# A change to a kernel

A Trainium2 kernel in Tile for eight cores. Each change is traced through the code before it is run; then its result is given, and at the end why.

## The inputs

From the reference program:

~~~python
D_MODEL = 1024
BATCH = 1
SEQ = 2048
DEPTH = 1
GRID_W = 64
CTX_LEN = 256
N_FOURIER_GROUPS = 4
FOURIER_GROUP_DIM = 128
FOURIER_WIDTH = N_FOURIER_GROUPS * FOURIER_GROUP_DIM
NA_HEADS = 8
HEAD_DIM = 64
NA_WIDTH = NA_HEADS * HEAD_DIM
IN_WIDTH = FOURIER_WIDTH + 3 * NA_WIDTH
WIN_ROWS = 8
WIN_COLS = 16
N_BRANCHES = 2
D_FF = 4 * D_MODEL
ROPE_THETA = 10000.0
NORM_EPS = 1e-6
N_MOD = 6
kernel_name = "hybrid_fourier_natten_dit_block"
_drawn_inputs = setup_float32
def setup_float32(seed: int = 0) -> dict:
    key = jax.random.key(0)
    ks = jax.random.split(key, 20)
    nrm = lambda k, shape, s: jax.random.normal(k, shape, jnp.float32) * s
    return {
        "x": nrm(ks[0], (BATCH, SEQ, D_MODEL), 1.0),
        "c": nrm(ks[1], (BATCH, D_MODEL), 1.0),
        "ctx": nrm(ks[2], (BATCH, CTX_LEN, D_MODEL), 1.0),
        "c_ctx": nrm(ks[3], (D_MODEL,), 1.0),
        "w_ada": nrm(ks[4], (DEPTH, D_MODEL, N_MOD * D_MODEL), D_MODEL ** -0.5),
        "b_ada": nrm(ks[5], (DEPTH, N_MOD * D_MODEL), 0.02),
        "norm1_g": 1.0 + nrm(ks[6], (DEPTH, D_MODEL), 0.02),
        "norm2_g": 1.0 + nrm(ks[7], (DEPTH, D_MODEL), 0.02),
        "w_in": nrm(ks[8], (DEPTH, D_MODEL, IN_WIDTH), D_MODEL ** -0.5),
        "q_norm_g": 1.0 + nrm(ks[9], (DEPTH, HEAD_DIM), 0.02),
        "k_norm_g": 1.0 + nrm(ks[10], (DEPTH, HEAD_DIM), 0.02),
        "rpb": nrm(ks[11], (DEPTH, NA_HEADS, 2 * WIN_ROWS - 1, 2 * WIN_COLS - 1), 0.1),
        "w_branch_gate": nrm(ks[12], (DEPTH, D_MODEL, N_BRANCHES * D_MODEL), D_MODEL ** -0.5),
        "w_fourier_out": nrm(ks[13], (DEPTH, FOURIER_WIDTH, D_MODEL), FOURIER_WIDTH ** -0.5),
        "w_attn_out": nrm(ks[14], (DEPTH, NA_WIDTH, D_MODEL), NA_WIDTH ** -0.5),
        "w_out": nrm(ks[15], (DEPTH, D_MODEL, D_MODEL), D_MODEL ** -0.5),
        "w_mlp1": nrm(ks[16], (DEPTH, D_MODEL, D_FF), D_MODEL ** -0.5),
        "w_mlp2": nrm(ks[17], (DEPTH, D_FF, D_MODEL), D_FF ** -0.5),
    }
def setup_float32(seed=0):
    import zlib
    import numpy as np
    out = dict(_drawn_inputs(seed))
    spreads = {}
    factors = {'norm1_g': 8.0, 'norm2_g': 3.38, 'q_norm_g': 8.0, 'k_norm_g': 8.0, 'rpb': 8.0}
    for name, (base, spread) in spreads.items():
        noise = np.random.default_rng([zlib.crc32(name.encode()), seed]).standard_normal(out[name].shape)
        drawn = base * np.exp(spread * noise) if base else spread * noise
        out[name] = __import__('jax').numpy.asarray(drawn.astype(out[name].dtype))
    for name, factor in factors.items():
        out[name] = (out[name] * factor).astype(out[name].dtype)
    return out
def setup_inputs():
    return {k: jnp.asarray(v).astype(jnp.bfloat16) for k, v in setup_float32(0).items()}
~~~

## The kernel

This version passes the check below.

~~~python
import numpy as np
import concourse.bass as bass
from concourse import mybir
BF = mybir.dt.bfloat16
F16 = mybir.dt.float16
F32 = mybir.dt.float32
ALU = mybir.AluOpType
AF = mybir.ActivationFunctionType
KB = 1024
GROUPS = [list(range(8))]
ENGINES = {getattr(mybir.EngineType, e) for e in ("PE", "SP", "Pool", "DVE", "Activation")}
def input_shard_spec():
    eight = ("core_a", "core_b", "hbm")
    return {
        "ctx": (None, eight, None),
        "rpb": (None, eight, None, None),
    }
def _tables():
    p = np.arange(128)
    ident = np.eye(128, dtype=np.float16)
    block = (p[:, None] // 16 == p[None, :] // 16).astype(np.float16)
    d = np.arange(128)[:, None]
    rt = np.concatenate(
        [np.cos(2 * np.pi * d * np.arange(65)[None] / 128), np.sin(2 * np.pi * d * np.arange(1, 64)[None] / 128)], 1
    ) / 16.0
    ones = np.ones((128, 128), np.float16)
    q, key = p, np.arange(64)
    c = q % 64
    a = q // 64
    cs = np.clip(c - 8, 0, 48)
    col_ok = (key[None] >= cs[:, None]) & (key[None] < cs[:, None] + 16)
    colmask = np.where(col_ok, 0.0, -30000.0)
    rho = np.arange(9)
    row_ok = (rho[None] >= a[:, None]) & (rho[None] < a[:, None] + 8)
    inner = np.where(row_ok[:, :, None] & col_ok[:, None, :], 0.0, -30000.0).reshape(128, 576)
    consts = np.concatenate([ident, block, rt, ones], 1).astype(np.float16)
    masks = np.concatenate([colmask, inner], 1).astype(np.float16)
    loc = 2 * p[:, None] + np.arange(2)[None]
    n = (loc // 128 * 1024 + loc % 128)[:, None, :] + 128 * np.arange(8)[None, :, None]
    k = 128 * np.arange(8)[:, None] + np.arange(128)[None]
    ang = 2 * np.pi * ((n[None, :, :, :, None] * k[:, None, None, None, :]) % 2048) / 2048
    cs_t = (np.stack([np.cos(ang), np.sin(ang)], 4) / 32.0).reshape(8, 128, 4096).astype(np.float16)
    i = p % 16
    freq = 10000.0 ** (-(2.0 * i) / 32.0)
    rope = np.zeros((8, 128, 2, 68), np.float16)
    for r in range(8):
        ang = freq[:, None] * np.concatenate([2 * r + np.array([0, 1, 16, 17]), np.arange(64)])[None]
        rope[r, :, 0], rope[r, :, 1] = np.cos(ang), np.sin(ang)
    flip = np.zeros((128, 128), np.float16)
    flip[p, a * 64 + 63 - c] = 1.0
    return consts, masks, cs_t, rope, flip
def kernel(tc, ins, outs):
    nc = tc.nc
    consts_np, masks_np, cs_np, rope_np, flip_np = _tables()
    t_consts = nc.inline_tensor(consts_np, name="t_consts")
    t_masks = nc.inline_tensor(masks_np, name="t_masks")
    t_cs = nc.inline_tensor(cs_np, name="t_cs")
    t_rope = nc.inline_tensor(rope_np, name="t_rope")
    t_flip = nc.inline_tensor(flip_np, name="t_flip")
    w_in = ins["w_in"][0].rearrange("(k p) n -> p k n", p=128)
    w_gate = ins["w_branch_gate"][0].rearrange("(k p) n -> p k n", p=128)
    w_fo = ins["w_fourier_out"][0].rearrange("(k p) n -> p k n", p=128)
    w_ao = ins["w_attn_out"][0].rearrange("(k p) n -> p k n", p=128)
    w_out = ins["w_out"][0].rearrange("(k p) n -> p k n", p=128)
    w_1 = ins["w_mlp1"][0].rearrange("(k p) n -> p k n", p=128)
    w_2 = ins["w_mlp2"][0].rearrange("(k p) n -> p k n", p=128)
    w_ada = ins["w_ada"][0].rearrange("(p k) n -> p k n", k=8)
    b_ada = ins["b_ada"]
    out = outs[0][0].rearrange("(t r p) n -> p r t n", r=8, t=2)
    with (
        tc.sbuf_pool(name="sb", bufs=1) as pool,
        tc.psum_pool(name="ps", bufs=1) as pp,
        tc.tile_pool(name="dr", bufs=1, space=bass.MemoryType.DRAM) as dpool,
        tc.manual_schedule(engines=ENGINES),
    ):
        cnt = [0]
        def S(name, shape, dt, off):
            cnt[0] += 1
            return pool.tile(shape, dt, name=f"{name}_{cnt[0]}", offset=int(off * KB))
        def mm(shape, dt=F32):
            return pp.tile(shape, dt, name="mm", tag="mm", bufs=3)
        def big(shape, dt=F32):
            return pp.tile(shape, dt, name="big", tag="big", bufs=2)
        def aux(shape, dt=F32):
            return pp.tile(shape, dt, name="aux", tag="aux", bufs=1)
        def after(inst, other, why):
            tc.add_manual_dep(
                inst.ins, other.ins.name,
                mybir.DependencyInfo(mybir.DependencyClass.Sync, mybir.DependencyReason.DATA), reason=why,
            )
        chain = []
        def load(dst, src, behind=None):
            d = nc.sync.dma_start(out=dst, in_=src)
            if behind is not None:
                after(d, behind, "the exchange goes first")
            elif len(chain) >= 2:
                after(d, chain[-2], "short DMA queue")
            chain.append(d)
            return d
        xt = S("xt", [128, 2, 1024], BF, 160)
        hxT = S("hxT", [128, 8, 288], F16, 164)
        qT = S("qT", [128, 8, 256], F16, 168.5)
        kT = S("kT", [128, 8, 288], F16, 172.5)
        vT = S("vT", [64, 8, 288], F16, 177)
        th = S("th", [128, 16, 256], F16, 181.5)
        cst = S("cst", [128, 512], F16, 189.5)
        ident, block, rtab, ones = (cst[:, 128 * i : 128 * i + 128] for i in range(4))
        msk = S("msk", [128, 640], F16, 190.5)
        colmask, inner = msk[:, 0:64], msk[:, 64:640]
        yrecv = S("yrecv", [128, 2, 8, 64], F16, 59)
        pall = S("pall", [128, 8, 2, 512], F16, 112)
        sm = 62.0
        ad1 = S("ad1", [128, 4], F32, sm)
        ad1all = S("ad1all", [128, 8, 2, 2], F32, sm + 0.125)
        ad2 = S("ad2", [128, 4], F32, sm + 0.25)
        ad2all = S("ad2all", [128, 4, 8], F32, sm + 0.375)
        sT = S("sT", [128, 8, 2], F16, sm + 0.5)
        gn = S("gn", [128, 64], F32, sm + 0.8125)
        gqk = S("gqk", [128, 16], F32, sm + 0.625)
        modA = S("modA", [128, 16], F32, sm + 0.6875)
        st = S("st", [128, 16], F32, sm + 0.75)
        cT = S("cT", [128, 2, 8], BF, sm + 1.125)
        cE = S("cE", [128, 2, 8], F32, sm + 1.1875)
        epsb = S("epsb", [128, 2], F32, sm + 1.25)
        nmx = S("nmx", [128, 16], F32, sm + 1.3125)
        rsum = S("rsum", [128, 32], F32, sm + 1.375)
        gn_r = S("gn_r", [64, 128], BF, sm + 1.5)
        gq_r = S("gq_r", [8, 16], BF, sm + 1.75)
        nc.scalar.dma_start(out=cT[:, 0], in_=ins["c"][0].rearrange("(p k) -> p k", k=8))
        nc.scalar.dma_start(out=cT[:, 1], in_=ins["c_ctx"].rearrange("(p k) -> p k", k=8))
        nc.scalar.preload_act_table_set("natural_log_exp_and_others")
        pid = nc.sync.partition_id()
        wad1 = S("wad1", [128, 8, 256], BF, 64)
        nc.sync.dma_start(out=xt[:, 0], in_=ins["x"][0][bass.ds(pid * 128, 128)])
        nc.sync.dma_start(out=wad1[:], in_=w_ada[:, :, bass.ds(pid * 256, 256)])
        nc.sync.dma_start(out=xt[:, 1], in_=ins["x"][0][bass.ds(pid * 128 + 1024, 128)])
        ct = S("ct", [32, 1024], BF, 128)
        rp = S("rp", [15, 128], BF, 56)
        rps = S("rps", [15, 31], BF, 56.25)
        nc.scalar.dma_start(out=ct[:], in_=ins["ctx"][0])
        nc.scalar.dma_start(out=cst[:], in_=t_consts[:, :])
        nc.gpsimd.dma_start(out=gq_r[0:4], in_=ins["q_norm_g"][0].rearrange("(j i) -> j i", j=4))
        nc.gpsimd.dma_start(out=gq_r[4:8], in_=ins["k_norm_g"][0].rearrange("(j i) -> j i", j=4))
        nc.gpsimd.dma_start(out=gn_r[0:8], in_=ins["norm1_g"][0].rearrange("(r c) -> r c", r=8))
        nc.gpsimd.dma_start(out=gn_r[8:16], in_=ins["norm2_g"][0].rearrange("(r c) -> r c", r=8))
        nc.gpsimd.dma_start(out=gn_r[16:64], in_=b_ada[0].rearrange("(r c) -> r c", r=48))
        nc.gpsimd.memset(qT[64:128], 0.0)
        nc.gpsimd.memset(kT[64:128], 0.0)
        win = {}
        for idx, g in enumerate((2, 1, 3, 0)):
            win[g] = S("win", [128, 8, 512], BF, 8 * idx)
        chain.append(nc.sync.dma_start(out=win[2][:, 4:8], in_=w_in[:, 4:8, 1024:1536]))
        rope = S("rope", [128, 2, 68], F16, 157)
        nc.sync.dma_start(out=rope[:], in_=t_rope[bass.ds(pid, 1)][0])
        nc.sync.dma_start(out=rps[:], in_=ins["rpb"][0, 0])
        zero = S("zero", [128, 512], F16, 133)
        nc.vector.memset(zero[:], 0.0)
        pk = [big([128, 2, 512]) for _ in range(2)]
        def warm(n, first=False):
            for i in range(n):
                for j in range(4):
                    if first and i == 0 or n > 1 or j == i % 4:
                        nc.tensor.matmul(
                            pk[j // 2][:, j % 2], lhsT=zero[:, 0:128], rhs=zero[:], start=first and i == 0, stop=False
                        )
        warm(2, first=True)
        nc.vector.memset(epsb[:, 0:1], 1e-6)
        nc.vector.memset(epsb[:, 1:2], 64e-6)
        with tc.collective(
            replica_groups=GROUPS,
            shared_outs=[ad1all[:], ad2all[:], kT[0:64], vT[:], qT[0:64], pall[:], yrecv[:]],
            sems=7,
        ) as cc:
            s_ad1, s_ad2, s_k, s_q, s_v, s_p, s_y = cc.sems
            nc.scalar.activation(out=cE[:], in_=cT[:], func=AF.Exp, scale=-1.0)
            nc.vector.tensor_scalar(out=cE[:], in0=cE[:], scalar1=1.0, scalar2=None, op0=ALU.add)
            nc.vector.reciprocal(out=cE[:], in_=cE[:])
            nc.vector.tensor_tensor(
                out=sT[:].rearrange("p k c -> p c k"), in0=cE[:], in1=cT[:], op=ALU.mult
            )
            pa = aux([128, 4])
            for m in range(2):
                o = pa[:, 2 * m : 2 * m + 2]
                for k in range(8):
                    nc.tensor.matmul(
                        o, lhsT=wad1[:, k, 128 * m : 128 * m + 128], rhs=sT[:, k], start=k == 0, stop=k == 7
                    )
            nc.vector.tensor_copy(ad1[:], pa[:])
            n = cc.remote_dma_broadcast_einops(
                ad1all[:].rearrange("p r m c -> p r (m c)"), ad1[:], remote_sem=s_ad1, repeat="R p f -> S p R f"
            )
            first = cc.last_trigger
            cc.wait_inc(s_ad1, n, acquire=[ad1all[:]])
            load(win[2][:, 0:4], w_in[:, 0:4, 1024:1536], behind=first)
            load(win[1][:], w_in[:, :, 512:1024])
            load(win[3][:], w_in[:, :, 1536:2048])
            rpd = dpool.tile([15, 128], BF, name="rpd")
            nc.gpsimd.memset(rp[:], 0.0)
            nc.gpsimd.tensor_copy(rp[:, 48:79], rps[:])
            nc.sync.dma_start(out=rpd[:], in_=rp[:])
            load(win[0][:], w_in[:, :, 0:512])
            flip = S("flip", [128, 128], F16, 56.5)
            nc.sync.dma_start(out=flip[:], in_=t_flip[:, :])
            nc.sync.dma_start(out=msk[:], in_=t_masks[:, :])
            tbf = S("tbf", [128, 14, 64], BF, 57)
            for a in range(2):
                src = bass.AP(rpd[:].tensor, rpd[:].offset + (1 - a) * 128, [[1, 64], [128, 14], [1, 64]])
                nc.sync.dma_start(out=tbf[64 * a : 64 * a + 64], in_=src)
            wg = [S("wg", [128, 8, 512], BF, off) for off in (64, 72, 80, 88)]
            load(wg[0][:], w_gate[:, :, 0:512])
            grep = S("grep", [8, 8, 16], BF, 61)
            nc.vector.tensor_copy(grep[:], gq_r[:].unsqueeze(1).to_broadcast([8, 8, 16]))
            pg = aux([128, 72])
            nc.tensor.matmul(pg[:, 0:64], lhsT=gn_r[:], rhs=ident[0:64, 0:64], start=True, stop=True)
            nc.tensor.matmul(
                pg[:, 64:72], lhsT=grep[:].rearrange("p a b -> p (a b)"), rhs=ident[0:8, 0:8], start=True, stop=True
            )
            sq = S("sq", [128, 1024], F16, 130)
            sqx = S("sqx", [128, 1024], F16, 136)
            xh = S("xh", [128, 2, 1024], F16, 132)
            ch = S("ch", [32, 1024], F16, 138)
            nc.scalar.activation(out=sq[:], in_=xt[:, 0], func=AF.Square, accum_out=st[:, 0:1])
            nc.vector.tensor_tensor_reduce(
                out=sqx[:], in0=xt[:, 1], in1=xt[:, 1], scale=1.0, scalar=0.0, op0=ALU.mult, op1=ALU.add,
                accum_out=st[:, 1:2],
            )
            nc.scalar.activation(out=sq[0:32], in_=ct[:], func=AF.Square, accum_out=st[0:32, 2:3])
            nc.vector.tensor_copy(gn[:], pg[:, 0:64])
            for a, b, pn in ((0, 2, 128), (2, 3, 32)):
                nc.scalar.activation(
                    out=st[0:pn, a:b], in_=st[0:pn, a:b], func=AF.Ln, scale=1.0 / 1024, bias=epsb[0:pn, 0:1]
                )
                nc.scalar.activation(out=st[0:pn, a:b], in_=st[0:pn, a:b], func=AF.Exp, scale=-0.5)
            for t in range(2):
                nc.vector.tensor_scalar(
                    out=xh[:, t], in0=xt[:, t], scalar1=st[:, t : t + 1], scalar2=None, op0=ALU.mult
                )
            nc.vector.tensor_scalar(out=ch[:], in0=ct[:], scalar1=st[0:32, 2:3], scalar2=None, op0=ALU.mult)
            px = [mm([128, 4, 256], F16) for _ in range(2)]
            pc = mm([128, 8, 32], F16)
            for t in range(2):
                for k in range(8):
                    nc.tensor.transpose(
                        px[k // 4][:, k % 4, 128 * t : 128 * t + 128], xh[:, t, 128 * k : 128 * k + 128], ident
                    )
            for k in range(8):
                nc.tensor.transpose(pc[:, k], ch[:, 128 * k : 128 * k + 128], ident[0:32, 0:32])
            wperm, tabs = {}, {}
            def permute(g, ks):
                for k in ks:
                    nc.vector.tensor_copy(
                        wperm[g][:, k].rearrange("p j h i -> p h j i"),
                        win[g][:, k].rearrange("p (h j i) -> p h j i", h=8, j=4),
                    )
            for g, off in ((2, 32), (1, 40)):
                wperm[g] = S("wperm", [128, 8, 4, 8, 16], BF, off)
            permute(2, range(4, 8))
            shf = ad1all[:, 0:4].rearrange("p r m c -> p (r m) c")
            scl = ad1all[:, 4:8].rearrange("p r m c -> p (r m) c")
            adl = ad1all[:].rearrange("p r m c -> p (r m) c")
            nc.vector.tensor_tensor(
                out=adl, in0=adl, in1=gn[:, 16:32].unsqueeze(2).to_broadcast([128, 16, 2]), op=ALU.add
            )
            for c in range(2):
                nc.vector.scalar_tensor_tensor(
                    out=modA[:, 8 * c : 8 * c + 8], in0=scl[:, :, c], scalar=1.0, in1=gn[:, 0:8],
                    op0=ALU.add, op1=ALU.mult,
                )
            hc = S("hc", [128, 8, 32], F32, 140)
            nc.vector.tensor_tensor(
                out=hc[:], in0=pc[:], in1=modA[:, 8:16].unsqueeze(2).to_broadcast([128, 8, 32]), op=ALU.mult
            )
            nc.vector.tensor_tensor(
                out=hxT[:, :, 256:288], in0=hc[:], in1=shf[:, :, 1:2].to_broadcast([128, 8, 32]), op=ALU.add
            )
            for k in range(4):
                nc.vector.tensor_scalar(
                    out=hxT[:, k, 0:256], in0=px[0][:, k], scalar1=modA[:, k : k + 1], scalar2=shf[:, k, 0:1],
                    op0=ALU.mult, op1=ALU.add,
                )
                nc.scalar.activation(
                    out=hxT[:, 4 + k, 0:256], in_=px[1][:, k], func=AF.Identity, scale=modA[:, 4 + k : 5 + k],
                    bias=shf[:, 4 + k, 0:1],
                )
            permute(2, range(4))
            nc.vector.tensor_copy(gqk[:, 0:4], pg[:, 64:68])
            nc.vector.tensor_scalar(out=gqk[:, 4:8], in0=pg[:, 68:72], scalar1=8.0, scalar2=None, op0=ALU.mult)
            nc.vector.tensor_scalar(out=gqk[:, 8:16], in0=gqk[:, 0:8], scalar1=-1.0, scalar2=None, op0=ALU.mult)
            permute(1, range(8))
            pat = "R (S i) j c -> S (i j) R c"
            def tables(w):
                T0 = S("T0", [128, 4, 256], F16, 48 + 4 * w)
                T1 = S("T1", [128, 4, 256], F16, 50 + 4 * w)
                for a in range(2):
                    for T, jj, src, neg in ((T0, 0, 0, 0), (T0, 1, 1, 1), (T1, 0, 1, 0), (T1, 1, 0, 0)):
                        j = 2 * a + jj
                        if a:
                            angle = rope[:, src, 4:68].unsqueeze(1).to_broadcast([128, 4, 64])
                        else:
                            angle = rope[:, src, 0:4].unsqueeze(2).to_broadcast([128, 4, 64])
                        o = T[:, j].rearrange("p (r c) -> p r c", r=4)
                        gain = gqk[:, 8 * neg + 4 * w + j : 8 * neg + 4 * w + j + 1]
                        if w:
                            nc.scalar.activation(out=o, in_=angle, func=AF.Copy, scale=gain)
                        else:
                            nc.gpsimd.tensor_scalar(out=o, in0=angle, scalar1=gain, scalar2=None, op0=ALU.mult)
                tabs[w] = (T0, T1)
            tables(1)
            tables(0)
            vr = S("vr", [128, 4, 288], F16, 150)
            def project_v(j):
                ps = mm([128, 288])
                for k in range(8):
                    nc.tensor.matmul(
                        ps[:], lhsT=win[3][:, k].rearrange("p (q j) -> p j q", j=4)[:, j], rhs=hxT[:, k],
                        start=k == 0, stop=k == 7,
                    )
                nc.scalar.copy(vr[:, j], ps[:])
                if j == 3:
                    n = cc.remote_dma_broadcast_einops(vT[:], vr[:], remote_sem=s_v, rearrange=pat)
                    cc.wait_inc(s_v, n, acquire=[vT[:]])
            def project(w, g):
                nt = 288 if w else 256
                raw = S("raw", [128, 4, nt], F16, 128 if w else 130.5)
                sqk = S("sqk", [128, 4, nt], BF, 133 if w else 135.5)
                wp = wperm[g][:].rearrange("p k j h i -> p k j (h i)")
                if w:
                    for k in (4, 5, 6, 7, 0, 1, 2, 3):
                        for j in range(4):
                            nc.tensor.matmul(
                                pk[j // 2][:, j % 2, 0:nt], lhsT=wp[:, k, j], rhs=hxT[:, k, 0:nt],
                                start=False, stop=k == 3,
                            )
                    for h in range(2):
                        rh = raw[:, 2 * h : 2 * h + 2]
                        nc.scalar.copy(rh, pk[h][:, :, 0:nt])
                        nc.vector.tensor_tensor(out=sqk[:, 2 * h : 2 * h + 2], in0=rh, in1=rh, op=ALU.mult)
                    return raw, sqk, nt
                for j in range(4):
                    ps = mm([128, nt])
                    for k in range(8):
                        nc.tensor.matmul(ps[:], lhsT=wp[:, k, j], rhs=hxT[:, k, 0:nt], start=k == 0, stop=k == 7)
                    nc.scalar.copy(raw[:, j], ps[:])
                    if j == 0:
                        rotate(1, *kp)
                    nc.vector.tensor_tensor(out=sqk[:, j], in0=raw[:, j], in1=raw[:, j], op=ALU.mult)
                return raw, sqk, nt
            def rotate(w, raw, sqk, nt):
                pss = aux([128, nt])
                for j in range(4):
                    nc.tensor.matmul(pss[:], lhsT=block, rhs=sqk[:, j], start=j == 0, stop=j == 3)
                lnv = S("lnv", [128, nt], F32, 138)
                rst = S("rst", [128, nt], F16, 139.25 if w else 140)
                nc.scalar.activation(out=lnv[:], in_=pss[:], func=AF.Ln, bias=epsb[:, 1:2])
                nc.scalar.activation(out=rst[:], in_=lnv[:], func=AF.Exp, scale=-0.5)
                T0, T1 = tabs[w]
                ro = S("ro", [128, 2, 2, nt], F16, 141 if w else 143.5)
                for hf, T in ((0, T0), (1, T1)):
                    m0 = S("m0", [128, 4, 256], F16, 146 + 2 * hf)
                    nc.vector.tensor_tensor(out=m0[:], in0=raw[:, :, 0:256], in1=T[:], op=ALU.mult)
                    mv = m0[:].rearrange("p (a b) t -> p a b t", b=2)
                    nc.vector.tensor_tensor(out=ro[:, :, hf, 0:256], in0=mv[:, :, 0], in1=mv[:, :, 1], op=ALU.add)
                if w:
                    for j in range(4):
                        nc.vector.tensor_scalar(
                            out=ro[:, j // 2, j % 2, 256:288], in0=raw[:, j, 256:288],
                            scalar1=gqk[:, 4 + j : 5 + j], scalar2=None, op0=ALU.mult,
                        )
                rv = ro[:].rearrange("p a b t -> p (a b) t")
                nc.vector.tensor_tensor(
                    out=rv, in0=rv, in1=rst[:].unsqueeze(1).to_broadcast([128, 4, nt]), op=ALU.mult
                )
                if w:
                    n = cc.remote_dma_broadcast_einops(kT[0:64], rv, remote_sem=s_k, rearrange=pat)
                    cc.wait_inc(s_k, n, acquire=[kT[0:64]])
                else:
                    n = cc.remote_dma_broadcast_einops(qT[0:64], rv, remote_sem=s_q, rearrange=pat)
                    cc.wait_inc(s_q, n, acquire=[qT[0:64]])
            fT = S("fT", [128, 4, 256], F16, 152.5)
            def four(g):
                ps = mm([128, 256])
                for k in range(8):
                    nc.tensor.matmul(
                        ps[:], lhsT=win[0][:, k, 128 * g : 128 * g + 128], rhs=hxT[:, k, 0:256],
                        start=k == 0, stop=k == 7,
                    )
                nc.scalar.copy(fT[:, g], ps[:])
            def gate(m):
                ps = mm([128, 256])
                for k in range(8):
                    nc.tensor.matmul(
                        ps[:], lhsT=wg[m // 4][:, k, 128 * (m % 4) : 128 * (m % 4) + 128], rhs=hxT[:, k, 0:256],
                        start=k == 0, stop=k == 7,
                    )
                nc.scalar.activation(out=th[:, m], in_=ps[:], func=AF.Tanh, scale=0.5)
            bE = {}
            bI = S("bI", [128, 832], F16, 0)
            def bias_tables():
                ptb = big([128, 2, 8, 64])
                for h in range(2):
                    nc.tensor.matmul(
                        ptb[:, h, 0:7].rearrange("p a b -> p (a b)"), lhsT=flip[:],
                        rhs=tbf[:, 7 * h : 7 * h + 7].rearrange("p a b -> p (a b)"), start=True, stop=True,
                    )
                tb = S("tb", [128, 14, 64], F16, 20)
                nc.scalar.copy(tb[:].rearrange("p (h a) b -> p h a b", h=2), ptb[:, :, 0:7])
                for e, (t, i0) in enumerate(((0, 6), (1, 4), (14, 2), (15, 0))):
                    bE[t] = S("bE", [128, 768], F16, 1.75 + 1.5 * e)
                    nc.vector.memset(bE[t][:, 512:768], 0.0)
                    nc.vector.tensor_tensor(
                        out=bE[t][:, 0:512].rearrange("p (a b) -> p a b", a=8), in0=tb[:, i0 : i0 + 8],
                        in1=colmask.unsqueeze(1).to_broadcast([128, 8, 64]), op=ALU.add,
                    )
                nc.vector.memset(bI[:, 512:768], 0.0)
                for c0, c1, i0 in ((0, 512, 0), (512, 576, 768)):
                    nc.vector.tensor_tensor(
                        out=bI[:, i0 : i0 + c1 - c0],
                        in0=tb[:, 2 + c0 // 64 : 2 + c1 // 64].rearrange("p a b -> p (a b)"), in1=inner[:, c0:c1],
                        op=ALU.add,
                    )
            kp = project(1, 2)
            qp = project(0, 1)
            project_v(0)
            rotate(0, *qp)
            for j in range(1, 4):
                project_v(j)
            bias_tables()
            four(0)
            four(1)
            four(2)
            four(3)
            pq = S("pq", [128, 2, 512], F16, 155)
            for t in range(2):
                ps = mm([128, 4, 128])
                for g in range(4):
                    nc.tensor.matmul(
                        ps[:, g], lhsT=fT[:, g].rearrange("p (m e) -> p e m", e=2)[:, t], rhs=rtab,
                        start=True, stop=True,
                    )
                nc.scalar.copy(pq[:, t, 0:260].rearrange("p (g l) -> p g l", g=4), ps[:, :, 0:65])
                nc.vector.tensor_copy(pq[:, t, 260:512].rearrange("p (g l) -> p g l", g=4), ps[:, :, 65:128])
            n = cc.remote_dma_broadcast_einops(pall[:], pq[:], remote_sem=s_p, repeat="R p a f -> S p R a f")
            cc.wait_inc(s_p, n, acquire=[pall[:]])
            p_sent = cc.last_trigger
            load(wg[1][:], w_gate[:, :, 512:1024], behind=p_sent)
            wad2 = S("wad2", [128, 8, 512], BF, 104)
            load(wad2[:], w_ada[:, :, bass.ds(pid * 512 + 2048, 512)])
            csb = S("csb", [128, 8, 2, 2, 128], F16, 96)
            load(csb[:].rearrange("p a b c d -> p (a b c d)"), t_cs[bass.ds(pid, 1)][0])
            load(wg[2][:], w_gate[:, :, 1024:1536])
            load(wg[3][:], w_gate[:, :, 1536:2048])
            fo = S("fo", [128, 4, 1024], BF, 128)
            load(fo[:], w_fo)
            ao = S("ao", [128, 4, 1024], BF, 136)
            load(ao[:], w_ao)
            wo = S("wo", [128, 8, 1024], BF, 144)
            for h in range(2):
                load(wo[:, :, 512 * h : 512 * h + 512], w_out[:, :, 512 * h : 512 * h + 512])
            yout = S("yout", [128, 16, 64], F16, 27)
            live = {}
            prs = [S("pr", [128, 896], F16, 16 + 1.75 * i) for i in range(2)]
            for pr in prs:
                nc.gpsimd.memset(pr[:, 832:896], 0.0)
            def geom(t):
                edge = t in bE
                return edge, 768 if edge else 832, min(max(t - 2, 0), 12)
            def score(t):
                edge, nk, b0 = geom(t)
                bias = bE[t] if edge else bI
                ps = big([128, 1024])
                qs = qT[:, t % 8, 128 * (t // 8) : 128 * (t // 8) + 128]
                cuts = [b0, 8, b0 + 4] if b0 < 8 < b0 + 4 else [b0, b0 + 4]
                for u0, u1 in zip(cuts, cuts[1:]):
                    h, r0 = u0 // 8, u0 % 8
                    nc.tensor.matmul(
                        ps[:, 128 * (u0 - b0) : 128 * (u1 - b0)], lhsT=qs,
                        rhs=kT[:, r0 : r0 + u1 - u0, 128 * h : 128 * h + 128], start=True, stop=True,
                    )
                if not edge:
                    h, r0 = (b0 + 4) // 8, (b0 + 4) % 8
                    nc.tensor.matmul(
                        ps[:, 768:832], lhsT=qs, rhs=kT[:, r0, 128 * h : 128 * h + 64], start=True, stop=True
                    )
                nc.tensor.matmul(ps[:, 512:768], lhsT=qs, rhs=kT[:, :, 256:288], start=True, stop=True)
                sc = S("sc", [128, 832], F32, 8 + 3.5 * (t % 2))
                nc.vector.tensor_tensor_reduce(
                    out=sc[:, 0:nk], in0=ps[:, 0:nk], in1=bias[:, 0:nk], scale=-1.0, scalar=3.0e38, op0=ALU.add,
                    op1=ALU.min, accum_out=nmx[:, t : t + 1],
                )
                pr = prs[t % 2]
                nc.scalar.activation(
                    out=pr[:, 0:nk], in_=sc[:, 0:nk], func=AF.Exp, scale=-1.0, bias=nmx[:, t : t + 1],
                    accum_out=rsum[:, t : t + 1],
                )
                live[t] = pr
            vtok = S("vtok", [128, 18, 64], F16, 24)
            pv = mm([128, 16, 64], F16)
            pv2 = aux([128, 2, 64], F16)
            for u in range(16):
                nc.tensor.transpose(
                    pv[:, u], vT[:, u % 8, 128 * (u // 8) : 128 * (u // 8) + 128], ident[0:64, 0:64]
                )
            vc = S("vc", [64, 8, 32], F16, 36)
            nc.vector.tensor_copy(vc[:], vT[:, :, 256:288])
            for u in range(2):
                nc.tensor.transpose(
                    pv2[:, u], vc[:, 4 * u : 4 * u + 4].rearrange("d r t -> d (r t)"), ident[0:64, 0:64]
                )
            nc.vector.tensor_copy(vtok[:, 0:16], pv[:])
            nc.vector.tensor_copy(vtok[:, 16:18], pv2[:])
            def flip_p(t):
                edge, nk, b0 = geom(t)
                pr = live[t]
                pt = mm([128, 7, 128], F16)
                nu = 6 if edge else 7
                for u in range(nu):
                    nc.tensor.transpose(pt[:, u], pr[:, 128 * u : 128 * u + 128], ident)
                pT = S("pT", [128, 7, 128], F16, 19.5 + 1.75 * (t % 2))
                nc.vector.tensor_copy(pT[:, 0:nu], pt[:, 0:nu])
                live[t] = pT
            def values(t):
                edge, nk, b0 = geom(t)
                pT = live.pop(t)
                units = [b0, b0 + 1, b0 + 2, b0 + 3, 16, 17] + ([] if edge else [b0 + 4])
                if t % 8 == 0:
                    live["y"] = aux([128, 8, 64])
                pys = live["y"]
                for u, vi in enumerate(units):
                    nc.tensor.matmul(
                        pys[:, t % 8], lhsT=pT[:, u], rhs=vtok[:, vi], start=u == 0, stop=u == len(units) - 1
                    )
                nc.vector.reciprocal(out=rsum[:, 16 + t : 17 + t], in_=rsum[:, t : t + 1])
                nc.vector.tensor_scalar(
                    out=yout[:, t], in0=pys[:, t % 8], scalar1=rsum[:, 16 + t : 17 + t], scalar2=None, op0=ALU.mult
                )
            score(0)
            score(1)
            gate(0)
            eo = [S("eo", [128, 512], F16, 29 + e) for e in range(2)]
            yfT = S("yfT", [128, 4, 256], F16, 32)
            def seq(e):
                ps = mm([128, 512])
                for h, (c0, c1) in enumerate(((0, 260), (260, 512))):
                    for r in range(8):
                        nc.tensor.matmul(
                            ps[:, c0:c1], lhsT=csb[:, r, e, h], rhs=pall[:, r, e, c0:c1], start=r == 0, stop=r == 7
                        )
                nc.scalar.copy(eo[e][:], ps[:])
            def spread(t):
                ab = S("ab", [128, 512], F16, 34 + t)
                nc.vector.tensor_tensor(
                    out=ab[:], in0=eo[0][:], in1=eo[1][:], op=ALU.subtract if t else ALU.add
                )
                A = ab[:, 0:260].rearrange("p (g l) -> p g l", g=4)
                B = ab[:, 260:512].rearrange("p (g l) -> p g l", g=4)
                yf = S("yf", [128, 4, 128], F16, 36 + t)
                nc.vector.tensor_copy(yf[:, :, 0:65:64], A[:, :, 0:65:64])
                nc.vector.tensor_tensor(out=yf[:, :, 1:64], in0=A[:, :, 1:64], in1=B, op=ALU.subtract)
                full = yf[:]
                rev = bass.AP(full.tensor, full.offset + 127, [full.ap[0], [128, 4], [-1, 63]])
                nc.vector.tensor_tensor(out=rev, in0=A[:, :, 1:64], in1=B, op=ALU.add)
                return yf
            def flip_y(t, yf):
                pt = mm([128, 4, 128], F16)
                for g in range(4):
                    nc.tensor.transpose(pt[:, g], yf[:, g], ident)
                nc.scalar.copy(yfT[:, :, 128 * t : 128 * t + 128], pt[:])
            uf = S("uf", [128, 8, 256], F16, 40)
            def merge_f(m):
                ps = mm([128, 256])
                for k in range(4):
                    nc.tensor.matmul(
                        ps[:], lhsT=fo[:, k, 128 * m : 128 * m + 128], rhs=yfT[:, k], start=k == 0, stop=k == 3
                    )
                nc.vector.scalar_tensor_tensor(
                    out=uf[:, m], in0=th[:, m], scalar=1.0, in1=ps[:], op0=ALU.add, op1=ALU.mult
                )
            gb = S("gb", [128, 2, 1024], F32, 48)
            dg = [S("dg", [128, 8, 128], F16, 44 + 2 * w) for w in range(2)]
            def diagonal(w):
                col, f = ((0, 0.5), (3, 1.0))[w]
                for k in range(8):
                    nc.gpsimd.tensor_scalar(
                        out=dg[w][:, k], in0=ident, scalar1=ad2all[:, col, k : k + 1], scalar2=f, op0=ALU.mult,
                        op1=ALU.mult,
                    )
            def gains(w):
                for h in range(2):
                    ps = mm([128, 512])
                    nc.tensor.matmul(
                        ps[:], lhsT=ones, rhs=dg[w][:, 4 * h : 4 * h + 4].rearrange("p a b -> p (a b)"),
                        start=True, stop=True,
                    )
                    nc.scalar.copy(gb[:, w, 512 * h : 512 * h + 512], ps[:])
            mod2 = S("mod2", [128, 8], F32, 61.5)
            def finish_ada():
                a2 = ad2all[:].rearrange("p m k -> p (m k)")
                nc.vector.tensor_tensor(out=a2, in0=a2, in1=gn[:, 32:64], op=ALU.add)
                nc.vector.scalar_tensor_tensor(
                    out=mod2[:], in0=ad2all[:, 2], scalar=1.0, in1=gn[:, 8:16], op0=ALU.add, op1=ALU.mult
                )
            def ada2():
                pa = mm([128, 8])
                for m in range(4):
                    o = pa[:, 2 * m : 2 * m + 2]
                    for k in range(8):
                        nc.tensor.matmul(
                            o, lhsT=wad2[:, k, 128 * m : 128 * m + 128], rhs=sT[:, k], start=k == 0, stop=k == 7
                        )
                nc.vector.tensor_copy(ad2[:], pa[:].rearrange("p (m c) -> p m c", c=2)[:, :, 0])
                n = cc.remote_dma_broadcast_einops(
                    ad2all[:].rearrange("p m (h f) -> p (m h) f", h=2), ad2[:], remote_sem=s_ad2,
                    repeat="R p f -> S p R f",
                )
                cc.wait_inc(s_ad2, n, acquire=[ad2all[:]])
            fill = {t: [lambda t=t: gate(t + 1)] for t in range(15)}
            fill[15] = []
            yfs = {}
            fill[5].append(ada2)
            fill[6].append(lambda: seq(0))
            fill[7].append(lambda: seq(1))
            fill[8].append(lambda: yfs.update({0: spread(0), 1: spread(1)}))
            fill[9].append(lambda: flip_y(0, yfs[0]))
            fill[10] += [lambda: flip_y(1, yfs[1]), finish_ada]
            fill[11].append(lambda: diagonal(0))
            fill[12].append(lambda: diagonal(1))
            fill[14].append(lambda: merge_f(0))
            fill[15].append(lambda: merge_f(1))
            for t in range(16):
                flip_p(t)
                for f in fill[t]:
                    f()
                if t < 14:
                    score(t + 2)
                values(t)
            n = cc.remote_dma_broadcast_einops(
                yrecv[:], yout[:], remote_sem=s_y, rearrange="R p (a S) f -> S p a R f"
            )
            cc.wait_inc(s_y, n, acquire=[yrecv[:]])
            y_sent = cc.last_trigger
            w1, w2 = [], {}
            for g in range(8):
                w1.append(S("w1", [128, 8, 512], BF, (64, 72, 96, 112, 120, 80, 104, 88)[g]))
                load(w1[g][:], w_1[:, :, 512 * g : 512 * g + 512], behind=y_sent if g == 4 else None)
            nc.scalar.preload_act_table_set("natural_log_exp_and_others")
            for m in range(2, 6):
                merge_f(m)
            gains(0)
            gains(1)
            yaT = S("yaT", [128, 4, 256], F16, 38)
            for t in range(2):
                pt = mm([128, 4, 128], F16)
                for g in range(4):
                    nc.tensor.transpose(
                        pt[:, g], yrecv[:, t, 2 * g : 2 * g + 2].rearrange("p a b -> p (a b)"), ident
                    )
                (nc.scalar.copy if t else nc.vector.tensor_copy)(yaT[:, :, 128 * t : 128 * t + 128], pt[:])
            merge_f(6)
            merge_f(7)
        mg = S("mg", [128, 8, 256], F16, 168.5)
        for m in range(8):
            ps = mm([128, 256])
            for k in range(4):
                nc.tensor.matmul(
                    ps[:], lhsT=ao[:, k, 128 * m : 128 * m + 128], rhs=yaT[:, k], start=k == 0, stop=k == 3
                )
            ua = S("ua", [128, 256], F16, 36 + 0.5 * (m % 2))
            nc.vector.scalar_tensor_tensor(
                out=ua[:], in0=th[:, 8 + m], scalar=1.0, in1=ps[:], op0=ALU.add, op1=ALU.mult
            )
            nc.vector.tensor_tensor(out=mg[:, m], in0=uf[:, m], in1=ua[:], op=ALU.add)
        x2 = S("x2", [128, 2, 1024], F16, 172.5)
        h2T = S("h2T", [128, 8, 256], F16, 164)
        aT = [S("aT", [128, 8, 256], BF, 128 + 4 * q) for q in range(4)]
        for g in range(8):
            h, q = g // 4, g % 4
            w2[g] = S("w2", [128, 8, 512], BF, (0, 8, 16, 24, 32, 40, 144, 152)[g])
            load(w2[g][:], w_2[:, 8 * q : 8 * q + 8, 512 * h : 512 * h + 512])
        def hidden(m, t0, t1):
            nt = t1 - t0
            ps = mm([128, nt])
            for k in range(8):
                nc.tensor.matmul(
                    ps[:], lhsT=w1[m // 4][:, k, 128 * (m % 4) : 128 * (m % 4) + 128], rhs=h2T[:, k, t0:t1],
                    start=k == 0, stop=k == 7,
                )
            rl = S("rl", [128, 256], BF, 186.5 + 0.5 * (m % 2))
            nc.scalar.activation(out=rl[:, 0:nt], in_=ps[:], func=AF.Relu)
            nc.vector.tensor_tensor(out=aT[m // 8][:, m % 8, t0:t1], in0=rl[:, 0:nt], in1=rl[:, 0:nt], op=ALU.mult)
        def wout(t, c0, c1, slot, between=None):
            ps = big([128, c1 - c0])
            for k in range(8):
                nc.tensor.matmul(
                    ps[:], lhsT=mg[:, k, 128 * t : 128 * t + 128], rhs=wo[:, k, c0:c1], start=k == 0, stop=k == 7
                )
            of = S("of", [128, c1 - c0], F16, 180.5 + c0 / 512)
            nc.vector.tensor_tensor(out=of[:], in0=ps[:], in1=gb[:, 0, c0:c1], op=ALU.mult)
            if between is not None:
                between()
            nc.vector.tensor_tensor(out=x2[:, t, c0:c1], in0=of[:], in1=xt[:, t, c0:c1], op=ALU.add)
            sq = S("sq2", [128, c1 - c0], F16, 176.5 + 2 * t + c0 / 512)
            nc.scalar.activation(
                out=sq[:], in_=x2[:, t, c0:c1], func=AF.Square, accum_out=st[:, 3 + slot : 4 + slot]
            )
        def norm(t, slots):
            c = 3 + slots[0]
            for e in slots[1:]:
                nc.vector.tensor_tensor(
                    out=st[:, c : c + 1], in0=st[:, c : c + 1], in1=st[:, 3 + e : 4 + e], op=ALU.add
                )
            r_ = st[:, 10 + t : 11 + t]
            nc.scalar.activation(out=r_, in_=st[:, c : c + 1], func=AF.Ln, scale=1.0 / 1024, bias=epsb[:, 0:1])
            nc.scalar.activation(out=r_, in_=r_, func=AF.Exp, scale=-0.5)
        xh2 = [S("xh2", [128, 1024], F16, 182.5 + 2 * t) for t in range(2)]
        def scaled(t):
            nc.vector.tensor_scalar(
                out=xh2[t][:], in0=x2[:, t], scalar1=st[:, 10 + t : 11 + t], scalar2=None, op0=ALU.mult
            )
        def flip_x(t):
            pt = [mm([128, 4, 128], F16) for _ in range(2)]
            for k in range(8):
                nc.tensor.transpose(pt[k // 4][:, k % 4], xh2[t][:, 128 * k : 128 * k + 128], ident)
            return pt
        def shift(t, pt):
            for k in range(4):
                nc.vector.tensor_scalar(
                    out=h2T[:, k, 128 * t : 128 * t + 128], in0=pt[0][:, k], scalar1=mod2[:, k : k + 1],
                    scalar2=ad2all[:, 1, k : k + 1], op0=ALU.mult, op1=ALU.add,
                )
                j = 4 + k
                nc.scalar.activation(
                    out=h2T[:, j, 128 * t : 128 * t + 128], in_=pt[1][:, k], func=AF.Identity,
                    scale=mod2[:, j : j + 1], bias=ad2all[:, 1, j : j + 1],
                )
        def hidden_tok(t, g):
            ps = big([128, 512])
            for k in range(8):
                nc.tensor.matmul(
                    ps[:], lhsT=h2T[:, k, 128 * t : 128 * t + 128], rhs=w1[g][:, k], start=k == 0, stop=k == 7
                )
            rt = S("rt", [128, 512], BF, 56 + g)
            nc.scalar.activation(out=rt[:], in_=ps[:], func=AF.Relu)
            at = S("at", [128, 512], BF, (187.5 if t else 58) + g)
            nc.vector.tensor_tensor(out=at[:], in0=rt[:], in1=rt[:], op=ALU.mult)
            toks[t, g] = at
        def flip_a(t):
            for g in range(2):
                pt = mm([128, 4, 128], BF)
                for u in range(4):
                    nc.tensor.transpose(pt[:, u], toks[t, g][:, 128 * u : 128 * u + 128], identb)
                nc.vector.tensor_copy(aT[0][:, 4 * g : 4 * g + 4, 128 * t : 128 * t + 128], pt[:])
        toks = {}
        identb = S("identb", [128, 128], BF, 61.25)
        nc.vector.tensor_copy(identb[:], ident)
        wout(0, 0, 512, 0)
        wout(0, 512, 1024, 1)
        norm(0, (0, 1))
        wout(1, 0, 512, 2, between=lambda: scaled(0))
        wout(1, 512, 768, 3)
        pa = flip_x(0)
        wout(1, 768, 1024, 4, between=lambda: shift(0, pa))
        norm(1, (2, 3, 4))
        scaled(1)
        hidden_tok(0, 0)
        pb = flip_x(1)
        shift(1, pb)
        hidden_tok(0, 1)
        hidden_tok(1, 0)
        flip_a(0)
        hidden_tok(1, 1)
        for m in range(8, 10):
            hidden(m, 0, 256)
        flip_a(1)
        for m in range(10, 32):
            hidden(m, 0, 256)
        pieces = [(0, 0, 512, 0), (0, 0, 512, 1), (1, 0, 512, 0), (1, 0, 256, 1), (1, 256, 512, 1)]
        orecv = [S("orecv", [128, 8, c1 - c0], BF, 64 + 8 * q) for q, (_, c0, c1, _) in enumerate(pieces)]
        with tc.collective(replica_groups=GROUPS, shared_outs=[o[:] for o in orecv], sems=5) as cc:
            for q, (h, c0, c1, t) in enumerate(pieces):
                ps = big([128, c1 - c0])
                for k in range(32):
                    nc.tensor.matmul(
                        ps[:], lhsT=aT[k // 8][:, k % 8, 128 * t : 128 * t + 128],
                        rhs=w2[4 * h + k // 8][:, k % 8, c0:c1], start=k == 0, stop=k == 31,
                    )
                cs_ = slice(512 * h + c0, 512 * h + c1)
                of = S("of", [128, c1 - c0], F32, 56 + 2 * (q % 2))
                nc.vector.tensor_tensor(out=of[:], in0=ps[:], in1=gb[:, 1, cs_], op=ALU.mult)
                ob = S("ob", [128, c1 - c0], BF, 104 + q)
                nc.vector.tensor_tensor(out=ob[:], in0=of[:], in1=x2[:, t, cs_], op=ALU.add)
                n = cc.remote_dma_broadcast_einops(orecv[q][:], ob[:], remote_sem=cc.sems[q], repeat="R p f -> S p R f")
                cc.wait_inc(cc.sems[q], n, acquire=[orecv[q][:]])
                nc.sync.dma_start(out=out[:, :, t, cs_], in_=orecv[q][:])
~~~

## The check

Each version is built for the chip and then run in the instruction-level simulator with its race detector on. The run must end, and the outputs must be finite and agree with the reference within bounds. A version can fail by a data race, a semaphore race, a deadlock, NaN or inf, wrong values, a read of memory that it has not written, or a refusal by the build. The simulator fills memory that was never written with NaN and refuses most reads of bytes that still belong to an earlier tile. Tile gives a tile its slot at its first write; tiles of one tag take their slots in the order in which the code first writes them, while other ready work may be reordered; a deadlock over slots is found when the kernel is built.

## Change 1, to the kernel above

~~~diff
--- before.py
+++ after.py
@@ -156,14 +156,15 @@
         zero = S("zero", [128, 512], F16, 133)
         nc.vector.memset(zero[:], 0.0)
         pk = [big([128, 2, 512]) for _ in range(2)]
-        def warm(n, first=False):
-            for i in range(n):
-                for j in range(4):
-                    if first and i == 0 or n > 1 or j == i % 4:
-                        nc.tensor.matmul(
-                            pk[j // 2][:, j % 2], lhsT=zero[:, 0:128], rhs=zero[:], start=first and i == 0, stop=False
-                        )
-        warm(2, first=True)
+        warmed = [0]
+        def warm(n):
+            for _ in range(n):
+                j = warmed[0] % 4
+                nc.tensor.matmul(
+                    pk[j // 2][:, j % 2], lhsT=zero[:, 0:128], rhs=zero[:], start=warmed[0] < 4, stop=False
+                )
+                warmed[0] += 1
+        warm(15)
         nc.vector.memset(epsb[:, 0:1], 1e-6)
         nc.vector.memset(epsb[:, 1:2], 64e-6)
         with tc.collective(
@@ -215,6 +216,7 @@
             nc.tensor.matmul(
                 pg[:, 64:72], lhsT=grep[:].rearrange("p a b -> p (a b)"), rhs=ident[0:8, 0:8], start=True, stop=True
             )
+            warm(7)
             sq = S("sq", [128, 1024], F16, 130)
             sqx = S("sqx", [128, 1024], F16, 136)
             xh = S("xh", [128, 2, 1024], F16, 132)
@@ -245,6 +247,7 @@
                     )
             for k in range(8):
                 nc.tensor.transpose(pc[:, k], ch[:, 128 * k : 128 * k + 128], ident[0:32, 0:32])
+            warm(5)
             wperm, tabs = {}, {}
             def permute(g, ks):
                 for k in ks:
@@ -319,6 +322,7 @@
                 if j == 3:
                     n = cc.remote_dma_broadcast_einops(vT[:], vr[:], remote_sem=s_v, rearrange=pat)
                     cc.wait_inc(s_v, n, acquire=[vT[:]])
+                    load(wg[1][:], w_gate[:, :, 512:1024], behind=cc.last_trigger)
             def project(w, g):
                 nt = 288 if w else 256
                 raw = S("raw", [128, 4, nt], F16, 128 if w else 130.5)
@@ -442,9 +446,8 @@
             n = cc.remote_dma_broadcast_einops(pall[:], pq[:], remote_sem=s_p, repeat="R p a f -> S p R a f")
             cc.wait_inc(s_p, n, acquire=[pall[:]])
             p_sent = cc.last_trigger
-            load(wg[1][:], w_gate[:, :, 512:1024], behind=p_sent)
             wad2 = S("wad2", [128, 8, 512], BF, 104)
-            load(wad2[:], w_ada[:, :, bass.ds(pid * 512 + 2048, 512)])
+            load(wad2[:], w_ada[:, :, bass.ds(pid * 512 + 2048, 512)], behind=p_sent)
             csb = S("csb", [128, 8, 2, 2, 128], F16, 96)
             load(csb[:].rearrange("p a b c d -> p (a b c d)"), t_cs[bass.ds(pid, 1)][0])
             load(wg[2][:], w_gate[:, :, 1024:1536])
@@ -548,17 +551,17 @@
                 nc.scalar.copy(eo[e][:], ps[:])
             def spread(t):
                 ab = S("ab", [128, 512], F16, 34 + t)
-                nc.vector.tensor_tensor(
+                nc.gpsimd.tensor_tensor(
                     out=ab[:], in0=eo[0][:], in1=eo[1][:], op=ALU.subtract if t else ALU.add
                 )
                 A = ab[:, 0:260].rearrange("p (g l) -> p g l", g=4)
                 B = ab[:, 260:512].rearrange("p (g l) -> p g l", g=4)
                 yf = S("yf", [128, 4, 128], F16, 36 + t)
-                nc.vector.tensor_copy(yf[:, :, 0:65:64], A[:, :, 0:65:64])
-                nc.vector.tensor_tensor(out=yf[:, :, 1:64], in0=A[:, :, 1:64], in1=B, op=ALU.subtract)
+                nc.gpsimd.tensor_copy(yf[:, :, 0:65:64], A[:, :, 0:65:64])
+                nc.gpsimd.tensor_tensor(out=yf[:, :, 1:64], in0=A[:, :, 1:64], in1=B, op=ALU.subtract)
                 full = yf[:]
                 rev = bass.AP(full.tensor, full.offset + 127, [full.ap[0], [128, 4], [-1, 63]])
-                nc.vector.tensor_tensor(out=rev, in0=A[:, :, 1:64], in1=B, op=ALU.add)
+                nc.gpsimd.tensor_tensor(out=rev, in0=A[:, :, 1:64], in1=B, op=ALU.add)
                 return yf
             def flip_y(t, yf):
                 pt = mm([128, 4, 128], F16)
@@ -620,10 +623,10 @@
             fill[6].append(lambda: seq(0))
             fill[7].append(lambda: seq(1))
             fill[8].append(lambda: yfs.update({0: spread(0), 1: spread(1)}))
-            fill[9].append(lambda: flip_y(0, yfs[0]))
-            fill[10] += [lambda: flip_y(1, yfs[1]), finish_ada]
-            fill[11].append(lambda: diagonal(0))
-            fill[12].append(lambda: diagonal(1))
+            fill[9].append(finish_ada)
+            fill[10].append(lambda: diagonal(0))
+            fill[11].append(lambda: flip_y(0, yfs[0]))
+            fill[12] += [lambda: flip_y(1, yfs[1]), lambda: diagonal(1)]
             fill[14].append(lambda: merge_f(0))
             fill[15].append(lambda: merge_f(1))
             for t in range(16):
@@ -698,10 +701,12 @@
             if between is not None:
                 between()
             nc.vector.tensor_tensor(out=x2[:, t, c0:c1], in0=of[:], in1=xt[:, t, c0:c1], op=ALU.add)
-            sq = S("sq2", [128, c1 - c0], F16, 176.5 + 2 * t + c0 / 512)
-            nc.scalar.activation(
-                out=sq[:], in_=x2[:, t, c0:c1], func=AF.Square, accum_out=st[:, 3 + slot : 4 + slot]
-            )
+            if slot is not None:
+                c0 = c0 // 512 * 512
+                sq = S("sq2", [128, 512], F16, 176.5 + 2 * t + c0 / 512)
+                nc.scalar.activation(
+                    out=sq[:], in_=x2[:, t, c0 : c0 + 512], func=AF.Square, accum_out=st[:, 3 + slot : 4 + slot]
+                )
         def norm(t, slots):
             c = 3 + slots[0]
             for e in slots[1:]:
@@ -756,10 +761,10 @@
         wout(0, 512, 1024, 1)
         norm(0, (0, 1))
         wout(1, 0, 512, 2, between=lambda: scaled(0))
-        wout(1, 512, 768, 3)
+        wout(1, 512, 768, None)
         pa = flip_x(0)
-        wout(1, 768, 1024, 4, between=lambda: shift(0, pa))
-        norm(1, (2, 3, 4))
+        wout(1, 768, 1024, 3, between=lambda: shift(0, pa))
+        norm(1, (2, 3))
         scaled(1)
         hidden_tok(0, 0)
         pb = flip_x(1)
~~~

### Trace

1. The hunks, in order.
 - `warm` is rewritten with a counter `warmed`; `warm(15)` replaces `warm(2, first=True)`. It touches `zero` (SBUF, offset 133) and the two `pk` tiles (tag `big`, four banks).
 - `warm(7)` is added after the `pg` matmuls: same buffers.
 - `warm(5)` is added after the `pc` transposes: same buffers.
 - The `wg[1]` load moves into `project_v(3)`, behind the v exchange; the `wad2` load takes `behind=p_sent`.
 - `spread` moves from `nc.vector` to `nc.gpsimd`: `eo`, `ab`, `yf`.
 - The `fill` list is reordered: `finish_ada` at 9, `diagonal` at 10 and 12, `flip_y` at 11 and 12.
 - `wout` with `slot=None` skips the square; the later call squares a whole 512-column half. `norm(1, (2, 3))` replaces `(2, 3, 4)`.

2. The counter in `warm`. In `warm(15)`, trips 0 to 3 give j = 0, 1, 2, 3 with `start=True`; trip 4 gives j = 0 with `start=False`; trip 14 gives j = 2. `warm(7)` continues at count 15 (j = 3) and ends at 21 (j = 1). `warm(5)` runs counts 22 to 26, from j = 2 to j = 2. Each `pk[j // 2][:, j % 2]` is 512 fp32 = 2048 bytes, one bank. Does a start clear another group's bits? Each start falls in its own bank and comes before any accumulation there. The Trainium skill's PSUM page says `first_mm` clears the whole bank on the quadrants written; four starts in four banks do not disturb each other. As long as `zero` holds zeros, the later `start=False` matmuls of `project(1, 2)` accumulate onto zeros. The PSUM side closes.

3. The operand `zero`. It is `S("zero", [128, 512], F16, 133)`: 1024 bytes per partition, from 133 to 134 KiB. `nc.vector.memset(zero[:], 0.0)` is its only write. In the old code its last reads were the eight matmuls before the collective. Now `warm(7)` and `warm(5)` read it later. Which tiles share bytes 133 to 134 KiB?
 - `ct` at 128, [32, 1024] BF, 2 KiB: 128 to 130. No.
 - `sq` at 130, 2 KiB: 130 to 132. No.
 - `xh` at 132, [128, 2, 1024] F16, 4 KiB: 132 to 136. It contains 133 to 134, the second half of `xh[:, 0]`.
 - `sqx` at 136 to 138, `ch` at 138 to 140. No.
 - In `project(1, 2)`, `raw` starts at 128 and `sqk` at 133. They are written later than `warm(5)`.

4. `warm(7)` against `xh`. It stands before the statement `out=xh[:, t], in0=xt[:, t]`. Its reads of `zero` precede the first write of `xh` in the code, and nothing between writes 133 to 134 KiB. The write of `xh` has to wait for these matmuls, which wait only for the `pg` matmuls ahead of them on TensorE. Those need `gn_r` and `grep`, which do not depend on `xh`. This call closes.

5. `warm(5)` against `xh`. The order in the code is: the `tensor_scalar` writes of `xh[:, 0]` and `xh[:, 1]` on VectorE; the transposes `xh[:, t, 128 * k : 128 * k + 128]` on TensorE; the `pc` transposes; then `warm(5)` with `lhsT=zero[:, 0:128], rhs=zero[:]`. So `zero` is read after `xh` has been given the same bytes. Does anything refill `zero`? No: there is one memset, and no second tile named `zero`.

6. What follows in the dependency graph. Tile generates one release per tile, which depends on all accessors of the tile. The accessors of `zero` now include the five matmuls of `warm(5)`. The first write of `xh`, which takes the overlapping bytes, must wait for that release. The matmuls of `warm(5)` come after the `px` transposes on TensorE, and the Trainium skill's tensor-engine page states that matmuls start and complete in program order, with only weight loads pulled ahead. Those transposes read `xh`, so they wait for the write of `xh`. The loop is: `xh` write, then transposes, then `warm(5)`, then the release of `zero`, then the `xh` write. It closes on itself.

7. Could the schedule move `warm(5)` ahead of the transposes? The block is `tc.manual_schedule(engines=ENGINES)` with all five engines listed, so TensorE follows the written order. Could `xh` instead be placed over `zero` without a wait? Then `warm(5)` would read a tile whose bytes belong to `xh`, and finite normalised x values would be multiplied into `pk`. That would be refused as a read of another tile's data, or would give wrong k. The cycle is the nearer reading because slots are taken at first write and given back after the last accessor.

8. The moved loads. `wg[1]` is 72 to 80 KiB, 8 KiB. `wad1` holds 64 to 68 and `wg[0]` 64 to 72; none reaches 72. `cc.last_trigger` in `project_v(3)` is read right after the `vT` broadcast, so it names that trigger. `wad2` at 104 to 112 waits on `p_sent`, defined one line above. The next loads chain on `chain[-2]`. These close.

9. `spread` on GpSimd. `eo`, `ab` and `yf` all lie in SBUF, so the ban on PSUM for this engine is not met. `rev` has dim 0 `full.ap[0]` and later steps 128 and -1: offsets 127 down to 65 in each group, 63 columns, matching `A[:, :, 1:64]`. Columns 0 and 64 come from the copy, 1 to 63 from the subtraction, so all 128 are written. `ab` is read on the same 16-partition slices that its core wrote, and Tile adds its semaphores. It closes.

10. The `fill` order. `ada2` runs at 5, `finish_ada` at 9, `diagonal(0)` at 10, `diagonal(1)` at 12, and `gains` after the loop: `ad2all` gets its bias before either diagonal reads it. `spread` at 8 precedes `flip_y` at 11 and 12; `merge_f(0)` at 14 reads `yfT` after both. Tag `mm` is taken and consumed in order. It closes.

11. `wout`. For (1, 512, 768, None), `of` is at 181.5 KiB and x2 columns 512 to 768 are written. For (1, 768, 1024, 3), `of` at 182 is made before `c0` is set to 512; `sq2` lies at 176.5 + 2 + 1 = 179.5 to 180.5, clear of `of`. The square reads columns 512 to 1024, both quarters written. The accumulator is `st[:, 6:7]`, and `norm(1, (2, 3))` adds column 6 to column 5. It closes.

12. Weighing. One fault stands: `warm(5)` keeps `zero` alive past the tile `xh` that lies over it. It does not depend on timing. Every other hunk closes. The expected form is a deadlock over the bytes at 133 KiB, found at build; the next possible form is a refused read of another tile's bytes.

Verdict before the run: it deadlocks (chance of passing: 4 in 100).

### Result

The version deadlocked.

~~~text
concourse.bass_interp.DeadlockException: Deadlock detected!
Tile xh_46_240 (needed by I-250, InstTensorScalarPtr from kernel.py::237) is waiting for a slot of tag 'offset=135168 bytes=4096 bufs=1 align_bytes=32' of pool 'sb' (bufs=1); live tiles on the bytes of that tag's free slots: zero_36_159.
If tiles on the same bytes must be live at the same time, give one of them other bytes, for example with offset= or a larger ring window.
Core 0, ins I-251, InstTensorScalarPtr from kernel.py::237 deadlocked waiting for instruction I-250, InstTensorScalarPtr from kernel.py::237 to start in instruction I-251
Core 0, ins I-252, InstTensorScalarPtr from kernel.py::240 deadlocked waiting for instruction I-251, InstTensorScalarPtr from kernel.py::237 to start in instruction I-252
Core 0, ins I-256, InstMatmult from kernel.py::245 deadlocked waiting for instruction I-250, InstTensorScalarPtr from kernel.py::237 to complete in instruction I-256
Core 0, ins I-257, InstMatmult from kernel.py::245 deadlocked waiting for instruction I-250, InstTensorScalarPtr from kernel.py::237 to complete in instruction I-257
Core 0, ins I-257, InstMatmult from kernel.py::245 deadlocked waiting for instruction I-256, InstMatmult from kernel.py::245 to start in instruction I-257
Core 0, ins I-258, InstMatmult from kernel.py::245 deadlocked waiting for instruction I-256, InstMatmult from kernel.py::245 to start in instruction I-258
Core 0, ins I-259, InstMatmult from kernel.py::245 deadlocked waiting for instr
~~~

## Trying a fix

Steps 5 and 6 found it: xh_46_240, 4096 bytes at offset 135168 (132 KiB), waits for zero_36_159, which warm(5) still reads. zero needs bytes that nothing takes before warm(5). At 158 KiB only the much later wo and w2[7] follow.

~~~diff
--- before.py
+++ after.py
@@ -154,5 +154,5 @@
         nc.sync.dma_start(out=rope[:], in_=t_rope[bass.ds(pid, 1)][0])
         nc.sync.dma_start(out=rps[:], in_=ins["rpb"][0, 0])
-        zero = S("zero", [128, 512], F16, 133)
+        zero = S("zero", [128, 512], F16, 158)
         nc.vector.memset(zero[:], 0.0)
         pk = [big([128, 2, 512]) for _ in range(2)]
~~~

zero now covers 158 to 159 KiB. pq ends at 157, rope takes 272 bytes from 157, and xt begins at 160, so xh waits for no warm matmul. wo covers 144 to 160, but its load stands far behind warm(5) and nothing before warm(5) needs it. The risk left is a race or value fault in the moved loads, spread or wout, which the deadlock hid; the trace and the recounted offsets show none. Chance of passing: 90 in 100.

The patched version passed the check.

The run confirms that the deadlock is gone and that the whole patched version, change 1 included, meets the check; it was not run on a chip. The patch cures the fault: all 27 warm matmuls stay, and only the address of `zero` moves, so no part of the change is given up. The moved loads, `spread`, the new `fill` order and `wout` passed together; no run tested one of them alone.

## Why change 1 failed

The deciding rule is that a tile frees its bytes only after its last access, and a first write over those bytes waits for that; the message's "live tiles" line shows the rule at work. Before the change, `warm(2, first=True)` held the last reads of `zero`. They stood ahead of both `xh` writes and of the transposes that read `xh`, so the release waited for nothing that came after it.

On a chip. The build stops while the instructions are being ordered, so no program exists and nothing reaches a chip.

The trace in hindsight. The forecast of a deadlock was right, and steps 5 and 6 decided it. Recounted and in agreement: the overlap at 133 to 134 KiB, the warm counts 0 to 14, 15 to 21 and 22 to 26, `of` at 181.5 and 182 KiB, `sq2` from 179.5 to 180.5, and `norm` adding column 6 to 5. Step 7's reading that the manual schedule keeps TensorE's written order rested on no printed definition; the result agrees with it. The trace named no second fault. The moved loads, `spread`, the new `fill` order and `wout` were not run in the failing version, since the build stopped first; the patched version carries these lines unchanged and passed.

To carry over. When a change adds a later read of an old scratch tile at a fixed offset, list the tiles whose bytes overlap it and that are first written after the scratch tile but before that read. Such a first write waits for the read. This is safe as long as the read does not in turn wait for that write, through data, through its engine's queue or in any other way; where a manual schedule fixes its engine's order, a read queued behind users of the overlapping tile does wait for it and closes a loop.
